# A change to a kernel

A Trainium2 kernel in Tile. Each change is traced through the code before it is run; then its result is given, and at the end why.

## The inputs

From the reference program:

~~~python
D_MODEL = 1024
BATCH = 1
SEQ = 256
DEPTH = 2
HEAD_DIM = 64
ROPE_DIM = HEAD_DIM // 4
ROPE_THETA = 500000.0
Q_BLOCK = 128
LN_EPS = 1e-5
DIFF_HEADS = 4
NSA_HEADS = 8
NSA_KV_HEADS = 2
NSA_CMP_LEN = 32
NSA_CMP_STRIDE = 16
NSA_CMP_HIDDEN = 256
NSA_SEL_LEN = 64
NSA_TOPK = 8
NSA_WINDOW = 512
NSA_Q_BLOCK = 64
NSA_N_BRANCH = 3
NSA_BIG = 1e4
NEG = -1e30
FOX_HEADS = D_MODEL // HEAD_DIM
FOX_WIDTH = FOX_HEADS * HEAD_DIM
D_FF = 4 * D_MODEL
ALPHA = (2 * DEPTH) ** 0.25
BETA = (8 * DEPTH) ** -0.25
N_EVEN = (DEPTH + 1) // 2
N_ODD = DEPTH // 2
DIFF_QK = DIFF_HEADS * 2 * HEAD_DIM
DIFF_V = DIFF_HEADS * 2 * HEAD_DIM
NSA_Q = NSA_HEADS * HEAD_DIM
NSA_KV = NSA_KV_HEADS * HEAD_DIM
EVEN_SPLITS = (DIFF_QK, DIFF_QK, DIFF_V, NSA_Q, NSA_KV, NSA_KV, NSA_KV, NSA_KV, NSA_KV, NSA_KV, NSA_HEADS * NSA_N_BRANCH)
EVEN_COLS = sum(EVEN_SPLITS)
EVEN_MIX = DIFF_V + NSA_Q
ODD_SPLITS = (FOX_WIDTH, FOX_WIDTH, FOX_WIDTH, FOX_HEADS)
ODD_COLS = sum(ODD_SPLITS)
DEPTH_2 = 1
def setup_inputs(seed=0):
    out = dict(first_inputs(seed))
    for name, value in second_inputs(seed + 1).items():
        if name != "x":
            out[name + "_2"] = value
    return out
def setup_inputs(seed=0):
    import zlib
    import numpy as np
    out = dict(_drawn_inputs(seed))
    spreads = {}
    factors = {'diff_subln': 3.785,
     'nsa_pe': 3.171,
     'nsa_cmp_b1': 5.353,
     'norm1_g_2': 2.817,
     'attn_sink_2': 64.0}
    for name, (base, spread) in spreads.items():
        noise = np.random.default_rng([zlib.crc32(name.encode()), seed]).standard_normal(out[name].shape)
        drawn = base * np.exp(spread * noise) if base else spread * noise
        out[name] = __import__('jax').numpy.asarray(drawn.astype(out[name].dtype))
    for name, factor in factors.items():
        out[name] = (out[name] * factor).astype(out[name].dtype)
    return out
~~~

## The kernel

This version passes the check below. Parts that the changes do not touch are left out, as marked.

~~~python
import math
from contextlib import ExitStack
import numpy as np
import concourse.bass as bass
import concourse.tile as tile
from concourse import mybir
from concourse._compat import with_exitstack
F32 = mybir.dt.float32
F32R = mybir.dt.float32r
BF16 = mybir.dt.bfloat16
I32 = mybir.dt.int32
AF = mybir.ActivationFunctionType
ALU = mybir.AluOpType
AX = mybir.AxisListType
P = 128
S = 256
D = 1024
ALPHA = 4.0 ** 0.25
NEG = -1e30
NE = 64
def constants():
    c = {}
# ... lines 23 to 33 left out
    col = np.tile(np.arange(64), 4).astype(np.float32)
# ... lines 35 to 47 left out
    U = (np.arange(S)[:, None] <= np.arange(S)[None]).astype(np.float32)
# ... lines 49 to 63 left out
def tile_net(ctx: ExitStack, tc: tile.TileContext, a, out, dbg=None):
    nc = tc.nc
    te, ve, se, ge, sy = nc.tensor, nc.vector, nc.scalar, nc.gpsimd, nc.sync
    x_in = a["x"][0]
    def dump(name, ap):
        if dbg and name in dbg:
            sy.dma_start(dbg[name], ap)
    def bc(ap, *shape):
        return ap.to_broadcast(list(shape))
    cp = ctx.enter_context(tc.tile_pool(name="cp", bufs=1))
    PSUM = bass.MemoryType.PSUM
    pmm = ctx.enter_context(tc.tile_pool(name="pmm", bufs=2, space=PSUM))
    ptp = ctx.enter_context(tc.tile_pool(name="ptp", bufs=2, space=PSUM))
    sm = ctx.enter_context(tc.tile_pool(name="sm", bufs=4))
    xp = ctx.enter_context(tc.tile_pool(name="xp", bufs=2))
    cur = {}
    def ps(tag):
        pool = {"mm": pmm, "tp": ptp}.get(tag) or cur[tag]
        return pool.tile([P, 512], F32, tag=tag, name="ps_" + tag)
    class psum_phase:
        def __init__(self, **tags):
            self.tags = tags
        def __enter__(self):
            self.es = ExitStack()
            cur.clear()
            for t, n in self.tags.items():
                cur[t] = self.es.enter_context(tc.tile_pool(name="p" + t, bufs=n, space=PSUM))
        def __exit__(self, *e):
            self.es.close()
    ident = cp.tile([P, P], F32, name="ident")
    ge.memset(ident, 0.0)
    ge.affine_select(out=ident, in_=ident, compare_op=ALU.not_equal, fill=1.0, base=0,
                     pattern=[[-1, P]], channel_multiplier=1)
    identb = cp.tile([P, P], BF16, name="identb")
    ve.tensor_copy(identb, ident)
    eps5 = cp.tile([P, 2], F32, name="eps5")
    ve.memset(eps5[:, 0:1], 1e-5)
    ve.memset(eps5[:, 1:2], 1e-6)
    x = xp.tile([P, 2, D], F32, tag="x", name="x0")
    for tb in range(2):
        sy.dma_start(x[:, tb], x_in[tb * P:(tb + 1) * P, :])
    def const(name, shape, src=None):
        t = cp.tile(shape, F32, name="c_" + name)
        sy.dma_start(t, a[name] if src is None else src)
        return t
# ... lines 109 to 113 left out
    maskb = cp.tile([P, 2, P], BF16, name="maskb")
    ve.tensor_copy(maskb, masks)
    dense = ctx.enter_context(ExitStack())
    xtp = dense.enter_context(tc.tile_pool(name="xtp", bufs=1))
    raw = dense.enter_context(tc.tile_pool(name="raw", bufs=5))
    hlp = dense.enter_context(tc.tile_pool(name="hlp", bufs=4))
    def load(src, k, n):
        t = raw.tile([P, k, n], F32, tag="raw", name="raw")
        sy.dma_start(t, src)
        return t
    def split(v, k, n):
        h = hlp.tile([P, k, n], F32R, tag="wh", name="wh")
        l = hlp.tile([P, k, n], F32R, tag="wl", name="wl")
        se.activation(h, v, AF.Copy)
        ve.tensor_tensor(l, v, h.bitcast(F32), op=ALU.subtract)
        return h, l
    def mm3(o, xh, xl, wh, wl, start, stop):
        te.matmul(o, xh, wh, start=start, stop=False, skip_group_check=True)
        te.matmul(o, xl, wh, start=False, stop=False, skip_group_check=True)
        te.matmul(o, xh, wl, start=False, stop=stop, skip_group_check=True)
# ... lines 134 to 146 left out
    def split_T(xx, xh, xl):
        for tb in range(2):
            for q in range(2):
                b = ps("tp")
                for j in range(4):
                    te.transpose(b[:, j * P:(j + 1) * P], xx[:, tb, (4 * q + j) * P:(4 * q + j + 1) * P], ident)
                hv = xh[:, 4 * q:4 * q + 4, tb * P:(tb + 1) * P]
                bv = b.rearrange("p (j t) -> p j t", j=4)
                se.activation(hv, bv, AF.Copy)
                ve.tensor_tensor(xl[:, 4 * q:4 * q + 4, tb * P:(tb + 1) * P], bv, hv.bitcast(F32), op=ALU.subtract)
    def xT_tiles():
        xh = xtp.tile([P, 8, S], F32R, tag="xh", name="xh")
        xl = xtp.tile([P, 8, S], F32R, tag="xl", name="xl")
        return xh, xl
    lns = ctx.enter_context(ExitStack())
    lnp = lns.enter_context(tc.tile_pool(name="lnp", bufs=1))
    def load_ln(layer, i):
        g = lnp.tile([P, D], F32, tag="lng", name="lng")
        b = lnp.tile([P, D], F32, tag="lnb", name="lnb")
        sy.dma_start(g, bc(a["ln_gain"][layer, i:i + 1, :], P, D))
        sy.dma_start(b, bc(a["ln_bias"][layer, i:i + 1, :], P, D))
        return g, b
    def ln(acc, xx, gb):
        g, b = gb
        y = xp.tile([P, 2, D], F32, tag="x", name="xn")
        for tb in range(2):
            st = sm.tile([P, 2, 6], F32, tag="st", name="st")
# ... lines 174 to 177 left out
            mv = sm.tile([P, 4], F32, tag="mv", name="mv")
# ... lines 179 to 185 left out
    def mlp(xh, xl, wup, wdn, mp):
        acc = [[ps("acc") for _ in range(2)] for _ in range(2)]
        def up(c):
# ... lines 189 to 202 left out
            hh = mp.tile([P, 4, S], F32R, tag="hh", name="hh")
            hl = mp.tile([P, 4, S], F32R, tag="hl", name="hl")
            for i in range(2):
                rr = mp.tile([P, 512], F32, tag="rr", name="rr")
                sq = mp.tile([P, 512], F32, tag="sq", name="sq")
# ... lines 208 to 212 left out
            return hh, hl
        def down(c, hh, hl):
            for r in range(2):
                r0 = c * 512 + r * 256
                t = load(wdn[r0:r0 + 256, :].rearrange("(k p) f -> p k f", p=P), 2, D)
                for k in range(2):
                    fb = 2 * r + k
                    wh, wl = split(t[:, k, :].rearrange("p (a b) -> p a b", a=2), 2, 512)
                    for tb in range(2):
                        s = slice(tb * P, tb * P + P)
                        for hf in range(2):
                            mm3(acc[tb][hf], hh[:, fb, s], hl[:, fb, s], wh[:, hf, :], wl[:, hf, :],
                                c == 0 and fb == 0, c == 7 and fb == 3)
# ... lines 226 to 232 left out
        return acc
    def out_part(mh, ml, w, hf, r, pt, first, last):
        t = load(w[r * 512:(r + 1) * 512, hf * 512:(hf + 1) * 512].rearrange("(k p) f -> p k f", p=P), 4, 512)
        for h2 in range(2):
            wh, wl = split(t[:, 2 * h2:2 * h2 + 2, :], 2, 512)
            for k in range(2):
                kt = 4 * r + 2 * h2 + k
                for tb in range(2):
                    s = slice(tb * P, tb * P + P)
                    mm3(pt[tb], mh[:, kt, s], ml[:, kt, s], wh[:, k, :], wl[:, k, :],
                        first and h2 == 0 and k == 0, last and h2 == 1 and k == 1)
    def rope16(v, H, tb, ap):
        t = ap.tile([P, 8, 16], F32, tag="ropet", name="ropet")
        r = rope[:, tb]
        ge.tensor_tensor(t[:, :H, 0:8], v[:, :, 8:16], bc(r[:, None, 16:24], P, H, 8), op=ALU.mult)
        ge.tensor_tensor(t[:, :H, 8:16], v[:, :, 0:8], bc(r[:, None, 24:32], P, H, 8), op=ALU.mult)
        ge.tensor_tensor(v[:, :, 0:16], v[:, :, 0:16], bc(r[:, None, 0:16], P, H, 16), op=ALU.mult)
        ge.tensor_tensor(v[:, :, 0:16], v[:, :, 0:16], t[:, :H, :], op=ALU.add)
    def to_T(dst, src, n, tb, eng):
        b = ps("tp")
        for j in range(n):
            te.transpose(b[:, j * P:(j + 1) * P], src[:, j * P:(j + 1) * P], ident)
        bv = b[:, :n * P].rearrange("p (j t) -> p j t", j=n)
        o = dst[:, :, tb * P:(tb + 1) * P]
        if eng is se:
            se.copy(o, bv)
        else:
            ve.tensor_copy(o, bv)
    def scores(q, k0, k1, ap, extra=None):
        pt = ap.tile([P, 2, 384], F32, tag="pt", name="pt")
        l = sm.tile([P, 2, 2], F32, tag="l", name="l")
        m = sm.tile([P, 2, 4], F32, tag="m", name="m")
# ... lines 265 to 281 left out
    def p_T(pv, ap, eng):
        b = ps("tp")
        for j in range(3):
            te.transpose(b[:, j * P:(j + 1) * P], pv[:, j * P:(j + 1) * P], ident)
        t = ap.tile([P, 384], F32, tag="pT", name="pT")
        if eng is se:
            se.copy(t, b[:, :384])
        else:
            ve.tensor_copy(t, b[:, :384])
        return t
    def hl_evac(b, mh, ml):
        se.activation(mh, b, AF.Copy)
        ve.tensor_tensor(ml, b, mh.bitcast(F32), op=ALU.subtract)
    def pv_pair(b, pts, v, start):
        for tb in range(2):
            for h in range(2):
                o = b[h * 64:h * 64 + 64, tb * P:S]
                te.matmul(o, v(h, tb), pts[h][:, tb * S:tb * S + S - tb * P], start=start and tb == 0, stop=False,
                          skip_group_check=True)
    xh, xl = xT_tiles()
    split_T(x, xh, xl)
    W = a["w_in_even"][0]
    def mix_tiles(mixp):
        return (mixp.tile([P, 8, S], F32R, tag="mh", name="mh"), mixp.tile([P, 8, S], F32R, tag="ml", name="ml"))
    with ExitStack() as es:
        mh, ml = mix_tiles(es.enter_context(tc.tile_pool(name="mix0", bufs=1)))
        ap = es.enter_context(tc.tile_pool(name="at0", bufs=2))
        a1 = es.enter_context(tc.tile_pool(name="at0s", bufs=1))
        gb = load_ln(0, 0)
        pe_sb = a1.tile([32, P], F32, name="pe_sb")
        sy.dma_start(pe_sb, a["nsa_pe"][0].rearrange("j (a b) d -> (j a) (b d)", b=2))
        b1_sb = a1.tile([64, 256], F32, name="b1_sb")
        for j in range(2):
            sy.dma_start(b1_sb[32 * j:32 * j + 32, :], bc(a["nsa_cmp_b1"][0, j:j + 1, :], 32, 256))
        w2_sb = a1.tile([P, 2, 2, 64], F32, name="w2_sb")
        sy.dma_start(w2_sb, a["nsa_cmp_w2"][0].rearrange("j (k p) d -> p j k d", p=P))
        lp = a1.tile([P, 256], F32, name="lp")
        sy.dma_start(lp, bc(a["diff_lambda"][0:1].rearrange("o a b -> o (a b)"), P, 256))
        g08 = a1.tile([P, P], F32, name="g08")
        sy.dma_start(g08, bc(a["diff_subln"][0:1, :], P, P))
        ve.tensor_scalar(g08, g08, 0.8, None, op0=ALU.mult)
        lt = sm.tile([P, 2, 64], F32, tag="lt", name="lt", bufs=1)
        lpv = lp.rearrange("p (a b c) -> p a b c", a=2, b=2)
        ve.tensor_mul(lt, lpv[:, :, 0, :], lpv[:, :, 1, :])
        ls = sm.tile([P, 4], F32, tag="ls", name="ls", bufs=1)
# ... lines 327 to 330 left out
        peT = a1.tile([P, 2, 16], F32, name="peT")
# ... lines 332 to 340 left out
        for br in ("s", "w"):
            kT[br] = a1.tile([P, 2, S], F32, name="kT" + br)
            v_sb[br] = a1.tile([P, 2, P], F32, name="v" + br)
        def kv_branch(br, psrc, tb):
            kd = ap.tile([P, 2, 2, 64], F32, tag="kd", name="kd")
            ve.tensor_copy(kd, bc(psrc[:, 0:128].rearrange("p (g d) -> p g d", g=2)[:, :, None, :], P, 2, 2, 64))
            rope16(kd.rearrange("p g e d -> p (g e) d"), 4, tb, ap)
            se.copy(v_sb[br][:, tb, :], psrc[:, 128:256])
            to_T(kT[br], kd.rearrange("p g e d -> p (g e d)"), 2, tb, ve)
        CT = [a1.tile([P, 16, 2, 16], F32, name=f"CT{j}") for j in range(2)]
        ptc = [ps("s") for _ in range(2)]
        for tb in range(2):
            h = ap.tile([P, 4, 2, 64], F32, tag="hc", name="hc")
# ... lines 354 to 370 left out
        gate = a1.tile([P, 2, 24], F32, name="gate")
        for tb in range(2):
            kv_branch("w", c2[tb][:, 0:256], tb)
            se.activation(gate[:, tb], c2[tb][:, 256:280], AF.Exp, scale=-1.0)
        ve.tensor_scalar(gate, gate, 1.0, None, op0=ALU.add)
        ve.reciprocal(gate, gate)
        gv = gate.rearrange("p t (h b) -> p t h b", b=3)
        def qk_chunk(c0, scale, name):
            pt = proj(xh, xl, W, c0, 512)
            T = a1.tile([P, 4, S], F32, name=name)
            for tb in range(2):
                h = ap.tile([P, 8, 64], F32, tag="hq", name="hq")
                se.activation(h.rearrange("p h d -> p (h d)"), pt[tb], AF.Copy, scale=scale)
                rope16(h, 8, tb, ap)
                to_T(T, h.rearrange("p h d -> p (h d)"), 4, tb, ve)
            return T
# ... lines 387 to 394 left out
        hid = a1.tile([64, 256], F32, name="hid")
# ... lines 396 to 400 left out
        hidT = a1.tile([P, 2, 32], F32, name="hidT")
        hidR = a1.tile([P, 2, 2, 4, 16], F32, name="hidR")
        bv = b[:, :128].rearrange("p (k j m) -> p k j m", k=2, j=2)
# ... lines 404 to 413 left out
        vblk = a1.tile([P, 8, 64], F32, name="vblk")
        ve.tensor_tensor(vblk, bc(b2[:, None, 0:64], P, 8, 64), bc(blk[:, :, None], P, 8, 64), op=ALU.mult)
        kcs = a1.tile([32, 2, 64], F32, name="kcs")
        ve.tensor_copy(kcs, bc(b[:32, None, 0:64], 32, 2, 64))
        kct = a1.tile([32, 2, 16], F32, name="kct")
# ... lines 419 to 424 left out
        kcT = a1.tile([P, 32], F32, name="kcT")
        ve.tensor_copy(kcT, b[:, 0:32])
        pcT = a1.tile([P, S], F32, name="pcT")
        for tb in range(2):
# ... lines 429 to 433 left out
            sc = ap.tile([P, 8, 16], F32, tag="scm", name="scm")
            r = sm.tile([P, 2, 8], F32, tag="scr", name="scr")
# ... lines 436 to 448 left out
        def nsa_pair(p):
# ... lines 450 to 453 left out
            for bi, br in ((1, "s"), (2, "w")):
                pt, l = scores(qnT[:, p], kT[br][:, g], kT[br][:, g], ap)
                f = sm.tile([P, 2, 2], F32, tag="f", name="f")
# ... lines 457 to 465 left out
        def diff_head(h, ob, va):
            pt, l = scores(qaT[:, h], kaT[:, h], kaT[:, h], ap)
            f = sm.tile([P, 2, 2], F32, tag="f", name="f")
# ... lines 469 to 483 left out
        va = a1.tile([P, 2, 512], F32, name="va")
        for tb in range(2):
# ... lines 486 to 493 left out
        acc0 = [ps("mm"), ps("mm")]
        out_part(mh, ml, wo, 0, 1, acc0, True, False)
        for qb in range(2):
            sq = ap.tile([P, 512], F32, tag="osq", name="osq")
            se.activation(sq, ob[qb], AF.Square)
            r = sm.tile([P, 4], F32, tag="orr", name="orr")
# ... lines 500 to 502 left out
            on = ap.tile([P, 512], F32, tag="on", name="on")
# ... lines 504 to 512 left out
        if dbg and "mix0" in dbg:
            mt = a1.tile([P, 8, S], F32, name="mt")
            ve.tensor_add(mt, mh.bitcast(F32), ml.bitcast(F32))
            dump("mix0", mt)
        with psum_phase(acc=2):
            out_part(mh, ml, wo, 0, 0, acc0, False, True)
            acc1 = [ps("acc"), ps("acc")]
# ... lines 520 to 525 left out
    def mlp_layer(layer, x):
        gb = load_ln(layer, 1)
        xh, xl = xT_tiles()
        split_T(x, xh, xl)
        with tc.tile_pool(name="mp", bufs=2) as mp, psum_phase(acc=4):
            acc = mlp(xh, xl, a["mlp_w_up"][layer], a["mlp_w_down"][layer], mp)
            return ln(acc, x, gb)
    x = mlp_layer(0, x)
    dump("x2", x)
    if dbg and "stop2" in dbg:
        return
    bp = ctx.enter_context(tc.tile_pool(name="bp", bufs=1, side="right"))
    identr = bp.tile([P, P], F32R, name="identr")
    ve.tensor_copy(identr, ident)
    kTa = bp.tile([P, 2, 512], F32, name="kTa")
    vall = bp.tile([P, 4, P], F32, name="vall")
    nsink = bp.tile([P, 8], F32, name="nsink")
    sy.dma_start(nsink, bc(a["attn_sink_2"][0:1, :], P, 8))
    ve.tensor_scalar(nsink, nsink, -1.0, None, op0=ALU.mult)
    modrow = [bp.tile([P, 512], F32, name=f"mod{g}") for g in range(3)]
    sT = bp.tile([P, 8, 32], F32, name="sT")
    cs = bp.tile([16, 3, P], F32, name="cs")
# ... lines 548 to 557 left out
    def ada(g, wp):
        bt = wp.tile([P, 512], F32, tag="adab", name="adab")
# ... lines 560 to 564 left out
        for kt in range(8):
            t = wp.tile([P, 2048], F32, tag="adaw", name="adaw", bufs=2)
# ... lines 567 to 570 left out
        ve.tensor_tensor(modrow[g], b, bt, op=ALU.add)
    def mod_bcast(which, src, wp):
        g, i0 = which // 2, (which % 2) * 2
        h = wp.tile([P, 512], F32R, tag="mbh", name="mbh")
        l = wp.tile([P, 512], F32R, tag="mbl", name="mbl")
        se.activation(h, modrow[g], AF.Copy)
        ve.tensor_tensor(l, modrow[g], h.bitcast(F32), op=ALU.subtract)
        out = []
        for i in range(2):
            r = 32 * (i0 + i) + src
            e = bc(identr[:, r:r + 1], P, P)
            b = ps("tp")
            te.matmul(b, e, h, start=True, stop=False)
            te.matmul(b, e, l, start=False, stop=True)
            out.append(b)
        return out
    def mod_affine(isc, ish, src, gname, wp):
        A = wp.tile([P, D], F32, tag=f"A{src}", name="A")
        B = wp.tile([P, D], F32, tag=f"B{src}", name="B")
        sy.dma_start(A, bc(a[gname][0:1, :], P, D))
        for i, b in enumerate(mod_bcast(isc, src, wp)):
            s = slice(i * 512, (i + 1) * 512)
            ve.scalar_tensor_tensor(A[:, s], b, 1.0, A[:, s], op0=ALU.add, op1=ALU.mult)
        for i, b in enumerate(mod_bcast(ish, src, wp)):
            se.copy(B[:, i * 512:(i + 1) * 512], b)
        return A, B
    def rms_mod(xx, A, B, hx, wp):
        for tb in range(2):
            scr = wp.tile([P, D], F32, tag="rscr", name="rscr")
            r = sm.tile([P, 2], F32, tag="rms", name="rms")
            se.activation(scr, xx[:, tb], AF.Square, accum_out=r[:, 0:1])
            se.activation(r[:, 0:1], r[:, 0:1], AF.Sqrt, bias=eps5[:, 1:2], scale=1.0 / D)
            ve.reciprocal(r[:, 1:2], r[:, 0:1])
            ve.scalar_tensor_tensor(hx[:, tb], xx[:, tb], r[:, 1:2], A, op0=ALU.mult, op1=ALU.mult)
            ve.tensor_add(hx[:, tb], hx[:, tb], B)
    Wi = a["w_in_2"][0]
    def kv2(pt, slot, rope_fn, wp):
        for tb in range(2):
            kd = wp.tile([P, 2, 2, 64], F32, tag="kd", name="kd")
            ve.tensor_copy(kd, bc(pt[tb][:, 0:128].rearrange("p (g d) -> p g d", g=2)[:, :, None, :], P, 2, 2, 64))
            if rope_fn:
                rope_fn(kd.rearrange("p g e d -> p (g e) d"), 4, tb)
            se.copy(vall[:, 2 * slot + tb, :], pt[tb][:, 128:256])
            to_T(kTa[:, :, slot * S:(slot + 1) * S], kd.rearrange("p g e d -> p (g e d)"), 2, tb, ve)
    with tc.tile_pool(name="cx", bufs=1) as wp, psum_phase(acc=4):
        ada(0, wp)
        A, B = mod_affine(1, 0, 1, "norm1_g_2", wp)
        cx = wp.tile([P, 2, D], F32, name="cx")
        for tb in range(2):
# ... lines 620 to 626 left out
    W = a["w_in_odd"][0]
    with ExitStack() as es:
        mh, ml = mix_tiles(es.enter_context(tc.tile_pool(name="mix1", bufs=1)))
        ap = es.enter_context(tc.tile_pool(name="at1", bufs=2))
        a1 = es.enter_context(tc.tile_pool(name="at1s", bufs=1))
        gb = load_ln(1, 0)
        wf = a1.tile([P, 8, 16], F32, name="wf")
        sy.dma_start(wf, W[:, 3072:3088].rearrange("(k p) f -> p k f", p=P))
        wfh = a1.tile([P, 8, 16], F32R, name="wfh")
        wfl = a1.tile([P, 8, 16], F32R, name="wfl")
        se.activation(wfh, wf, AF.Copy)
        ve.tensor_tensor(wfl, wf, wfh.bitcast(F32), op=ALU.subtract)
        fb = a1.tile([P, 16], F32, name="fb")
        sy.dma_start(fb, bc(a["fox_f_bias"][0:1, :], P, 16))
        cum = a1.tile([P, 2, S], F32, name="cum")
# ... lines 642 to 650 left out
        z = a1.tile([P, 6, 32], F32, name="z")
# ... lines 652 to 666 left out
        for tb in range(2):
            te.matmul(cq[:16, :S], z[:, 5, tb * 16:tb * 16 + 16], cum[:, tb, :], start=tb == 0, stop=tb == 1)
        zero = a1.tile([P, S], F32, name="zero")
        ge.memset(zero, 0.0)
        CK = a1.tile([P, S], F32R, name="CK")
# ... lines 672 to 674 left out
        E = a1.tile([P, 16], F32R, name="E")
        ve.tensor_tensor(E, ident[:, 0:16], ident[:, 32:48], op=ALU.add)
        va = a1.tile([P, 2, D], F32, name="fva")
        fqT = [a1.tile([P, 4, S], F32, name=f"fq{i}") for i in range(2)]
        fkT = [a1.tile([P, 4, S], F32, name=f"fk{i}") for i in range(2)]
        for half in range(2):
            for T, c0, sc_ in ((fqT, 0, 0.125), (fkT, 1024, 1.0)):
                pt = proj(xh, xl, W, c0 + half * 512, 512)
                for tb in range(2):
                    h = ap.tile([P, 512], F32, tag="hq", name="hq")
# ... lines 685 to 689 left out
            for p4 in range(4):
                p = half * 4 + p4
                def extra(b, h):
                    e = bc(E[:, 2 * p + h:2 * p + h + 1], P, P)
                    te.matmul(b[:, 0:P], e, CK[:, 0:P], start=False, stop=False, skip_group_check=True)
                    te.matmul(b[:, P:384], e, CK, start=False, stop=False, skip_group_check=True)
                pt, l = scores(fqT[half][:, p4], fkT[half][:, p4], fkT[half][:, p4], ap, extra)
                f = sm.tile([P, 2, 2], F32, tag="f", name="f")
# ... lines 698 to 707 left out
        acc0 = [ps("mm"), ps("mm")]
        out_part(mh, ml, wo, 0, 0, acc0, True, False)
        pa.__exit__()
        with psum_phase(acc=2):
            out_part(mh, ml, wo, 0, 1, acc0, False, True)
            acc1 = [ps("acc"), ps("acc")]
# ... lines 714 to 717 left out
    with tc.tile_pool(name="ad", bufs=1) as wp:
# ... lines 719 to 725 left out
    with tc.tile_pool(name="hx", bufs=1) as wp:
        A, B = mod_affine(1, 0, 0, "norm1_g_2", wp)
        hx = wp.tile([P, 2, D], F32, name="hx")
# ... lines 729 to 731 left out
    with ExitStack() as es:
        mh, ml = mix_tiles(es.enter_context(tc.tile_pool(name="mix2", bufs=1)))
        ap = es.enter_context(tc.tile_pool(name="at2", bufs=2))
        a1 = es.enter_context(tc.tile_pool(name="at2s", bufs=1))
        pa = psum_phase(s=3, o=1)
        pa.__enter__()
        ropex = a1.tile([P, 2, 64], F32, name="ropex")
        sy.dma_start(ropex, a["ropex"])
        band = a1.tile([P, 2, 4 * S], F32, name="band")
        sy.dma_start(band, a["band"])
        rcnt = a1.tile([P, 4, S], F32, name="rcnt")
        sy.dma_start(rcnt.rearrange("p g t -> p (g t)"), bc(a["rcnt"], P, 4 * S))
        pw = a1.tile([P, 4, P], F32, name="pw")
        sy.dma_start(pw, a["pool_w_2"][0].rearrange("g c d -> c g d"))
        psc = a1.tile([4, P], F32, name="psc")
        sy.dma_start(psc, a["pool_scale_2"][0].rearrange("(g p) -> g p", p=P))
        psT = a1.tile([P, 4], F32, name="psT")
# ... lines 749 to 751 left out
        def ropex_fn(v, H, tb):
# ... lines 753 to 757 left out
            t = ap.tile([P, 2, 8, 2, 16], F32, tag="rx", name="rx")
# ... lines 759 to 765 left out
        qT = a1.tile([P, 4, S], F32, name="qT")
        pt = proj(xh, xl, Wi, 0, 512)
        for tb in range(2):
            h = ap.tile([P, 8, 64], F32, tag="hq", name="hq")
# ... lines 770 to 772 left out
        for p in range(4):
            g = p // 2
            PT = [ap.tile([P, 4, S], F32, tag=f"PT{h}", name="PT") for h in range(2)]
            for qb in range(2):
                bs = [ps("s"), ps("s")]
                m = sm.tile([P, 2], F32, tag="m2", name="m2")
                l = sm.tile([P, 3, 2], F32, tag="l2", name="l2")
                pt = ap.tile([P, 2, 512], F32, tag="pt", name="pt")
# ... lines 781 to 812 left out
        psb = a1.tile([P, 2, 512], F32, name="psb")
        pt = proj(xh, xl, Wi, 768, 512)
        for tb in range(2):
            se.copy(psb[:, tb], pt[tb])
        for g in range(4):
# ... lines 818 to 820 left out
            d = ap.tile([P, S], F32, tag="pd", name="pd")
# ... lines 822 to 827 left out
        wo = a["w_out_2"][0]
        acc0 = [ps("mm"), ps("mm")]
        out_part(mh, ml, wo, 0, 1, acc0, True, False)
        pa.__exit__()
        with psum_phase(acc=2), tc.tile_pool(name="g1p", bufs=1) as gp:
            out_part(mh, ml, wo, 0, 0, acc0, False, True)
            acc1 = [ps("acc"), ps("acc")]
            out_part(mh, ml, wo, 1, 1, acc1, True, False)
            out_part(mh, ml, wo, 1, 0, acc1, False, True)
            G1 = gp.tile([P, D], F32, name="G1")
            for i, b in enumerate(mod_bcast(2, 0, gp)):
                se.copy(G1[:, i * 512:(i + 1) * 512], b)
            x5 = xp.tile([P, 2, D], F32, tag="x", name="x5")
            for tb in range(2):
                for hf in range(2):
                    s = slice(hf * 512, (hf + 1) * 512)
                    ve.tensor_tensor(x5[:, tb, s], (acc0, acc1)[hf][tb], G1[:, s], op=ALU.mult)
                    ve.tensor_add(x5[:, tb, s], x5[:, tb, s], x[:, tb, s])
        x = x5
    moe = ctx.enter_context(ExitStack())
    mo1 = moe.enter_context(tc.tile_pool(name="mo1", bufs=1, side="right"))
    xgh = mo1.tile([P, 2, 8, P], F32R, name="xgh")
    xgl = mo1.tile([P, 2, 8, P], F32R, name="xgl")
    Rr = mo1.tile([P, 2, S], F32R, name="Rr")
    posm = mo1.tile([P, 2, NE], F32, name="posm")
    cnt = mo1.tile([1, 32], I32, name="cnt")
    iota = mo1.tile([P, 4, NE], F32, name="iota")
    ge.iota(iota, pattern=[[NE, 4], [1, NE]], base=0, channel_multiplier=0, allow_small_or_imprecise_dtypes=True)
    G2 = mo1.tile([P, D], F32, name="G2")
    acc_p = moe.enter_context(tc.tile_pool(name="pacc", bufs=4, space=PSUM))
    acc = [[acc_p.tile([P, 512], F32, tag="acc", name="acc") for _ in range(2)] for _ in range(2)]
    with ExitStack() as es:
        a1 = es.enter_context(tc.tile_pool(name="rt", bufs=1))
        A, B = mod_affine(4, 3, 0, "norm2_g_2", a1)
        for i, b in enumerate(mod_bcast(5, 0, a1)):
            se.copy(G2[:, i * 512:(i + 1) * 512], b)
        hx = a1.tile([P, 2, D], F32, name="hx2")
# ... lines 865 to 868 left out
        for tb in range(2):
# ... lines 870 to 872 left out
        wr = a1.tile([P, 8, NE], F32, name="wr")
        sy.dma_start(wr, a["w_router_2"][0].rearrange("(k p) e -> p k e", p=P))
        rb = a1.tile([P, NE], F32, name="rb")
        sy.dma_start(rb, bc(a["router_bias_2"][0:1, :], P, NE))
        wrh = a1.tile([P, 8, NE], F32R, name="wrh")
        wrl = a1.tile([P, 8, NE], F32R, name="wrl")
        se.activation(wrh, wr, AF.Copy)
        ve.tensor_tensor(wrl, wr, wrh.bitcast(F32), op=ALU.subtract)
# ... lines 881 to 886 left out
        sc = a1.tile([P, 2, NE], F32, name="rsc")
        se.activation(sc, lg[:, 0:128].rearrange("p (t e) -> p t e", t=2), AF.Sigmoid)
        bi = a1.tile([P, 2, NE], F32, name="rbi")
        ve.tensor_tensor(bi, sc, bc(rb[:, None, :], P, 2, NE), op=ALU.add)
        bg = bi.rearrange("p t (g e) -> p (t g) e", e=8)
        m = a1.tile([P, 4, 16], F32, name="rm")
        eq = a1.tile([P, 16, 8], F32, name="req")
# ... lines 894 to 901 left out
        gs = a1.tile([P, 2, 16], F32, name="rgs")
# ... lines 903 to 905 left out
        v8 = a1.tile([P, 2, 8], F32, name="rv8")
        gr = a1.tile([P, 2, 16], F32, name="rgr")
        mask = a1.tile([P, 2, NE], F32, name="rmask")
        for tb in range(2):
# ... lines 910 to 915 left out
        for tb in range(2):
            ve.max(out=v8[:, tb], in_=bi[:, tb])
            ve.match_replace(out=mask[:, tb], in_to_replace=v8[:, tb], in_values=bi[:, tb], imm_value=1e30)
        ve.tensor_scalar(mask, mask, 1e30, None, op0=ALU.is_equal)
        gt = a1.tile([P, 2, NE], F32, name="rgt")
        rs = a1.tile([P, 2], F32, name="rrs")
        ve.tensor_tensor(gt, sc, mask, op=ALU.mult)
        ve.tensor_reduce(rs, gt, axis=AX.X, op=ALU.add)
        ve.reciprocal(rs, rs)
        for tb in range(2):
# ... lines 926 to 929 left out
        mkb = a1.tile([P, 2, NE], BF16, name="mkb")
        ve.tensor_copy(mkb, mask)
        tri = a1.tile([P, P], BF16, name="tri")
        ones = a1.tile([P, P], BF16, name="ones")
        ge.memset(ones, 1.0)
        ge.affine_select(out=tri, in_=ones, compare_op=ALU.is_gt, fill=0.0, base=0, pattern=[[1, P]],
                         channel_multiplier=-1)
# ... lines 937 to 943 left out
        ve.tensor_scalar(posm, posm, 1.0, None, op0=ALU.subtract)
        cf = a1.tile([1, 32], F32, name="cf")
        ve.tensor_reduce(cf, pq[:1, 128:192].rearrange("p (a b) -> p a b", b=2), axis=AX.X, op=ALU.max)
        ve.tensor_copy(cnt, cf)
        ap = es.enter_context(tc.tile_pool(name="shp", bufs=2))
# ... lines 949 to 958 left out
        hsh = a1.tile([P, 2, S], F32R, name="hsh")
        hsl = a1.tile([P, 2, S], F32R, name="hsl")
        for tb in range(2):
            sg = ap.tile([P, S], F32, tag="ssg", name="ssg")
# ... lines 963 to 969 left out
        for k in range(2):
            wh, wl = split(t[:, k, :].rearrange("p (a b) -> p a b", a=2), 2, 512)
            for tb in range(2):
                s = slice(tb * P, tb * P + P)
                for hf in range(2):
                    mm3(acc[tb][hf], hsh[:, k, s], hsl[:, k, s], wh[:, hf, :], wl[:, hf, :], k == 0, False)
    dense.close()
    wes = ctx.enter_context(ExitStack())
    wp = wes.enter_context(tc.tile_pool(name="wp", bufs=4))
    mp = wes.enter_context(tc.tile_pool(name="mop", bufs=2))
    def expert_w(e):
        w = wp.tile([P, 2, 8, S], F32, tag="wgu", name="wgu")
        sy.dma_start(w[:, 0], a["w_gate_2"][0, e].rearrange("(p j) f -> p j f", j=8))
        sy.dma_start(w[:, 1], a["w_up_2"][0, e].rearrange("(p j) f -> p j f", j=8))
        d = wp.tile([P, 2, D], F32, tag="wd", name="wd")
        sy.dma_start(d, a["w_down_2"][0, e].rearrange("(p j) f -> p j f", j=2))
        return w, d
    def select(e0, n, r):
        sel = mp.tile([P, 2, n, NE], F32R, tag=f"sel{n}", name="sel", bufs=n // 2)
        for tb in range(2):
            ve.tensor_tensor(sel[:, tb, :n], bc(iota[:, r, None, :], P, n, NE),
                             bc(posm[:, tb, e0:e0 + n, None], P, n, NE), op=ALU.is_equal)
        return sel
    def gather(sel, n):
        xe = mp.tile([P, 8, n * NE], F32, tag=f"xe{n}", name="xe", bufs=n // 2)
        N = n * NE
        for j2 in range(4):
            b = ps("tp")
            for j in range(2):
                o = b[:, j * S:j * S + N]
                for tb in range(2):
                    rhs = sel[:, tb, :n].rearrange("p e s -> p (e s)")
                    te.matmul(o, xgh[:, tb, 2 * j2 + j, :], rhs, start=tb == 0, stop=False)
                    te.matmul(o, xgl[:, tb, 2 * j2 + j, :], rhs, start=False, stop=tb == 1)
            bv = b.rearrange("p (j n) -> p j n", j=2)[:, :, :N]
            if j2 % 2:
                se.copy(xe[:, 2 * j2:2 * j2 + 2, :N], bv)
            else:
                ve.tensor_copy(xe[:, 2 * j2:2 * j2 + 2, :N], bv)
        return xe
    def pair(e0, sel, xe, q, W):
        b = ps("tp")
        for tb in range(2):
            te.matmul(b[:, tb * S:(tb + 1) * S], sel[:, tb, 2 * q:2 * q + 2].rearrange("p e s -> p (e s)"), Rr[:, tb, :],
                      start=True, stop=True)
        bv = b.rearrange("p (t n) -> p t n", t=2)
        sT_ = mp.tile([P, 2, P], F32R, tag="selT", name="selT")
        se.activation(sT_, bv[:, :, 0:P], AF.Copy)
        gsl = mp.tile([P, 1], F32, tag="gsl", name="gsl")
        for h in range(2):
            hs = slice(64 * h, 64 * h + 64)
            gvw = bv[hs, :, P:S].rearrange("p t (l e) -> p t l e", l=2)[:, :, :, e0 + h]
            ve.tensor_reduce(gsl[hs], gvw, axis=AX.XY, op=ALU.add)
        gu = ps("mm")
        for j in range(8):
            for h in range(2):
                te.matmul(gu[64 * h:64 * h + 64, :], xe[:, j, (2 * q + h) * NE:(2 * q + h + 1) * NE], W[h][0][:, :, j, :],
                          start=j == 0, stop=j == 7, skip_group_check=True)
        sg = mp.tile([P, S], F32, tag="sg", name="sg")
        se.activation(sg, gu[:, 0:S], AF.Silu)
        hh = mp.tile([P, 2, P], F32, tag="hh2", name="hh2")
        ve.tensor_tensor(hh.rearrange("p j q -> p q j"), sg.rearrange("p (q j) -> p q j", j=2),
                         gu[:, S:512].rearrange("p (q j) -> p q j", j=2), op=ALU.mult)
        b = ps("tp")
        for j in range(2):
            te.transpose(b[:, j * P:(j + 1) * P], hh[:, j, :], ident)
        hT = mp.tile([P, 2, P], F32, tag="hT2", name="hT2")
        se.copy(hT, b[:, 0:S].rearrange("p (j n) -> p j n", j=2))
        for hf in range(2):
            y = ps("mm")
            for j in range(2):
                for h in range(2):
                    te.matmul(y[64 * h:64 * h + 64, :], hT[:, j, 64 * h:64 * h + 64],
                              W[h][1][:, j, hf * 512:(hf + 1) * 512], start=j == 0, stop=j == 1, skip_group_check=True)
            yh = mp.tile([P, 512], F32R, tag="yh", name="yh")
            yl = mp.tile([P, 512], F32R, tag="yl", name="yl")
            se.activation(yh, y, AF.Copy, scale=gsl)
            ve.scalar_tensor_tensor(yl, y, gsl, yh.bitcast(F32), op0=ALU.mult, op1=ALU.subtract)
            for tb in range(2):
                te.matmul(acc[tb][hf], sT_[:, tb, :], yh, start=False, stop=False, skip_group_check=True)
                te.matmul(acc[tb][hf], sT_[:, tb, :], yl, start=False, stop=True, skip_group_check=True)
    for quad in range(NE // 4):
        sel = select(4 * quad, 4, 0)
        xe = gather(sel, 4)
        for q in range(2):
            e0 = 4 * quad + 2 * q
            Wt = [expert_w(e0), expert_w(e0 + 1)]
            pair(e0, sel, xe, q, Wt)
            tc.no_sync_barrier()
            nv = nc.values_load(cnt[0:1, e0 // 2:e0 // 2 + 1], min_val=0, max_val=256)
            def more(r):
                if r == 4:
                    return
                with tc.If(nv > 64 * r):
                    s2 = select(e0, 2, r)
                    pair(e0, s2, gather(s2, 2), 0, Wt)
                    more(r + 1)
            more(1)
            tc.no_sync_barrier()
    wes.close()
    fin = moe.enter_context(tc.tile_pool(name="fin", bufs=2))
    fg = fin.tile([P, D], F32, tag="fg", name="fg", bufs=1)
    sy.dma_start(fg, bc(a["final_g_2"][None, :], P, D))
    for tb in range(2):
        y = fin.tile([P, D], F32, tag="fy", name="fy")
        r = sm.tile([P, 2], F32, tag="rms", name="rms")
        for hf in range(2):
            s = slice(hf * 512, (hf + 1) * 512)
            ve.tensor_tensor(y[:, s], acc[tb][hf], G2[:, s], op=ALU.mult)
            ve.tensor_add(y[:, s], y[:, s], x[:, tb, s])
        scr = fin.tile([P, D], F32, tag="fs", name="fs")
        se.activation(scr, y, AF.Square, accum_out=r[:, 0:1])
# ... lines 1082 to 1085 left out
_INS = ['x', 'ln_gain', 'ln_bias', 'mlp_w_up', 'mlp_w_down', 'w_in_even', 'w_out_even', 'diff_lambda', 'diff_subln',
# ... lines 1087 to 1090 left out
_OUTS = [((1, 256, 1024), 'float32')]
def kernel(**inputs):
# ... lines 1093 to 1100 left out
    for name, a in data.items():
        arrays[f"in_{name}_dram"] = a
        args[name] = nc.dram_tensor(f"in_{name}_dram", a.shape, _mybir.dt.from_np(a.dtype), kind="ExternalInput").ap()
    outs = []
    for i, (shape, dtype) in enumerate(_OUTS):
        dt = _mybir.dt.from_np(np.dtype(dtype))
        outs.append(nc.dram_tensor(f"out_{i}_dram", shape, dt, kind="ExternalOutput").ap())
# ... lines 1108 to 1112 left out
~~~

## The check

Each version is built for the chip and then run in the instruction-level simulator with its race detector on. The run must end, and the outputs must be finite and agree with the reference within bounds. A version can fail by a data race, a semaphore race, a deadlock, NaN or inf, wrong values, a read of memory that it has not written, or a refusal by the build. The simulator fills memory that was never written with NaN and refuses most reads of bytes that still belong to an earlier tile. Tile gives a tile its slot at its first write; tiles of one tag take their slots in the order in which the code first writes them, while other ready work may be reordered; a deadlock over slots is found when the kernel is built.

## Change 1, to the kernel above

~~~diff
--- before.py
+++ after.py
@@ -115,8 +115,8 @@
     ve.tensor_copy(maskb, masks)
     dense = ctx.enter_context(ExitStack())
     xtp = dense.enter_context(tc.tile_pool(name="xtp", bufs=1))
-    raw = dense.enter_context(tc.tile_pool(name="raw", bufs=5))
-    hlp = dense.enter_context(tc.tile_pool(name="hlp", bufs=4))
+    raw = dense.enter_context(tc.tile_pool(name="raw", bufs=4))
+    hlp = dense.enter_context(tc.tile_pool(name="hlp", bufs=3))
     def load(src, k, n):
         t = raw.tile([P, k, n], F32, tag="raw", name="raw")
         sy.dma_start(t, src)
@@ -534,7 +534,17 @@
     dump("x2", x)
     if dbg and "stop2" in dbg:
         return
-    bp = ctx.enter_context(tc.tile_pool(name="bp", bufs=1, side="right"))
+    mo1 = ctx.enter_context(tc.tile_pool(name="mo1", bufs=1, side="right"))
+    xgh = mo1.tile([P, 2, 8, P], F32R, name="xgh")
+    xgl = mo1.tile([P, 2, 8, P], F32R, name="xgl")
+    Rr = mo1.tile([P, 2, S], F32R, name="Rr")
+    posm = mo1.tile([P, 2, NE], F32, name="posm")
+    cnt = mo1.tile([1, 32], I32, name="cnt")
+    iota = mo1.tile([P, 5, NE], F32, name="iota")
+    ge.iota(iota, pattern=[[NE, 5], [1, NE]], base=0, channel_multiplier=0, allow_small_or_imprecise_dtypes=True)
+    Gm = mo1.tile([P, D], F32, name="Gm")
+    bps = ctx.enter_context(ExitStack())
+    bp = bps.enter_context(tc.tile_pool(name="bp", bufs=1, side="right"))
     identr = bp.tile([P, P], F32R, name="identr")
     ve.tensor_copy(identr, ident)
     kTa = bp.tile([P, 2, 512], F32, name="kTa")
@@ -569,10 +579,10 @@
                 te.matmul(b[32 * i:32 * i + 32, :], sT[:, kt, :], t[:, i * 512:(i + 1) * 512], start=kt == 0,
                           stop=kt == 7, skip_group_check=True)
         ve.tensor_tensor(modrow[g], b, bt, op=ALU.add)
-    def mod_bcast(which, src, wp):
+    def mod_bcast(which, src):
         g, i0 = which // 2, (which % 2) * 2
-        h = wp.tile([P, 512], F32R, tag="mbh", name="mbh")
-        l = wp.tile([P, 512], F32R, tag="mbl", name="mbl")
+        h = xgh[:, 0, 0:4].rearrange("p a b -> p (a b)")
+        l = xgl[:, 0, 0:4].rearrange("p a b -> p (a b)")
         se.activation(h, modrow[g], AF.Copy)
         ve.tensor_tensor(l, modrow[g], h.bitcast(F32), op=ALU.subtract)
         out = []
@@ -588,10 +598,10 @@
         A = wp.tile([P, D], F32, tag=f"A{src}", name="A")
         B = wp.tile([P, D], F32, tag=f"B{src}", name="B")
         sy.dma_start(A, bc(a[gname][0:1, :], P, D))
-        for i, b in enumerate(mod_bcast(isc, src, wp)):
+        for i, b in enumerate(mod_bcast(isc, src)):
             s = slice(i * 512, (i + 1) * 512)
             ve.scalar_tensor_tensor(A[:, s], b, 1.0, A[:, s], op0=ALU.add, op1=ALU.mult)
-        for i, b in enumerate(mod_bcast(ish, src, wp)):
+        for i, b in enumerate(mod_bcast(ish, src)):
             se.copy(B[:, i * 512:(i + 1) * 512], b)
         return A, B
     def rms_mod(xx, A, B, hx, wp):
@@ -829,38 +839,28 @@
         acc0 = [ps("mm"), ps("mm")]
         out_part(mh, ml, wo, 0, 1, acc0, True, False)
         pa.__exit__()
-        with psum_phase(acc=2), tc.tile_pool(name="g1p", bufs=1) as gp:
+        with psum_phase(acc=2):
             out_part(mh, ml, wo, 0, 0, acc0, False, True)
             acc1 = [ps("acc"), ps("acc")]
             out_part(mh, ml, wo, 1, 1, acc1, True, False)
             out_part(mh, ml, wo, 1, 0, acc1, False, True)
-            G1 = gp.tile([P, D], F32, name="G1")
-            for i, b in enumerate(mod_bcast(2, 0, gp)):
-                se.copy(G1[:, i * 512:(i + 1) * 512], b)
+            for i, b in enumerate(mod_bcast(2, 0)):
+                se.copy(Gm[:, i * 512:(i + 1) * 512], b)
             x5 = xp.tile([P, 2, D], F32, tag="x", name="x5")
             for tb in range(2):
                 for hf in range(2):
                     s = slice(hf * 512, (hf + 1) * 512)
-                    ve.tensor_tensor(x5[:, tb, s], (acc0, acc1)[hf][tb], G1[:, s], op=ALU.mult)
+                    ve.tensor_tensor(x5[:, tb, s], (acc0, acc1)[hf][tb], Gm[:, s], op=ALU.mult)
                     ve.tensor_add(x5[:, tb, s], x5[:, tb, s], x[:, tb, s])
         x = x5
     moe = ctx.enter_context(ExitStack())
-    mo1 = moe.enter_context(tc.tile_pool(name="mo1", bufs=1, side="right"))
-    xgh = mo1.tile([P, 2, 8, P], F32R, name="xgh")
-    xgl = mo1.tile([P, 2, 8, P], F32R, name="xgl")
-    Rr = mo1.tile([P, 2, S], F32R, name="Rr")
-    posm = mo1.tile([P, 2, NE], F32, name="posm")
-    cnt = mo1.tile([1, 32], I32, name="cnt")
-    iota = mo1.tile([P, 4, NE], F32, name="iota")
-    ge.iota(iota, pattern=[[NE, 4], [1, NE]], base=0, channel_multiplier=0, allow_small_or_imprecise_dtypes=True)
-    G2 = mo1.tile([P, D], F32, name="G2")
     acc_p = moe.enter_context(tc.tile_pool(name="pacc", bufs=4, space=PSUM))
     acc = [[acc_p.tile([P, 512], F32, tag="acc", name="acc") for _ in range(2)] for _ in range(2)]
     with ExitStack() as es:
         a1 = es.enter_context(tc.tile_pool(name="rt", bufs=1))
         A, B = mod_affine(4, 3, 0, "norm2_g_2", a1)
-        for i, b in enumerate(mod_bcast(5, 0, a1)):
-            se.copy(G2[:, i * 512:(i + 1) * 512], b)
+        for i, b in enumerate(mod_bcast(5, 0)):
+            se.copy(Gm[:, i * 512:(i + 1) * 512], b)
         hx = a1.tile([P, 2, D], F32, name="hx2")
         rms_mod(x, A, B, hx, a1)
         dump("hx2", hx)
@@ -974,8 +974,10 @@
                 for hf in range(2):
                     mm3(acc[tb][hf], hsh[:, k, s], hsl[:, k, s], wh[:, hf, :], wl[:, hf, :], k == 0, False)
     dense.close()
+    bps.close()
+    NB = 5
     wes = ctx.enter_context(ExitStack())
-    wp = wes.enter_context(tc.tile_pool(name="wp", bufs=4))
+    wp = wes.enter_context(tc.tile_pool(name="wp", bufs=NB))
     mp = wes.enter_context(tc.tile_pool(name="mop", bufs=2))
     def expert_w(e):
         w = wp.tile([P, 2, 8, S], F32, tag="wgu", name="wgu")
@@ -984,38 +986,44 @@
         d = wp.tile([P, 2, D], F32, tag="wd", name="wd")
         sy.dma_start(d, a["w_down_2"][0, e].rearrange("(p j) f -> p j f", j=2))
         return w, d
-    def select(e0, n, r):
-        sel = mp.tile([P, 2, n, NE], F32R, tag=f"sel{n}", name="sel", bufs=n // 2)
-        for tb in range(2):
-            ve.tensor_tensor(sel[:, tb, :n], bc(iota[:, r, None, :], P, n, NE),
-                             bc(posm[:, tb, e0:e0 + n, None], P, n, NE), op=ALU.is_equal)
+    def select(e0):
+        sel = mp.tile([P, 2, 4, NE], F32R, tag="sel", name="sel")
+        for tb in range(2):
+            ve.tensor_tensor(sel[:, tb], bc(iota[:, 0, None, :], P, 4, NE),
+                             bc(posm[:, tb, e0:e0 + 4, None], P, 4, NE), op=ALU.is_equal)
+        return sel
+    def select2(e0, r):
+        sel = mp.tile([P, 2, 4, NE], F32R, tag="sel", name="selo")
+        for tb in range(2):
+            for i in range(2):
+                ve.tensor_tensor(sel[:, tb, 2 * i:2 * i + 2], bc(iota[:, r + i, None, :], P, 2, NE),
+                                 bc(posm[:, tb, e0:e0 + 2, None], P, 2, NE), op=ALU.is_equal)
         return sel
     def gather(sel, n):
-        xe = mp.tile([P, 8, n * NE], F32, tag=f"xe{n}", name="xe", bufs=n // 2)
-        N = n * NE
+        xe = mp.tile([P, 8, n * NE], F32, tag="xe", name="xe")
         for j2 in range(4):
             b = ps("tp")
             for j in range(2):
-                o = b[:, j * S:j * S + N]
+                o = b[:, j * S:(j + 1) * S]
                 for tb in range(2):
-                    rhs = sel[:, tb, :n].rearrange("p e s -> p (e s)")
+                    rhs = sel[:, tb].rearrange("p e s -> p (e s)")
                     te.matmul(o, xgh[:, tb, 2 * j2 + j, :], rhs, start=tb == 0, stop=False)
                     te.matmul(o, xgl[:, tb, 2 * j2 + j, :], rhs, start=False, stop=tb == 1)
-            bv = b.rearrange("p (j n) -> p j n", j=2)[:, :, :N]
+            bv = b.rearrange("p (j n) -> p j n", j=2)
             if j2 % 2:
-                se.copy(xe[:, 2 * j2:2 * j2 + 2, :N], bv)
+                se.copy(xe[:, 2 * j2:2 * j2 + 2], bv)
             else:
-                ve.tensor_copy(xe[:, 2 * j2:2 * j2 + 2, :N], bv)
+                ve.tensor_copy(xe[:, 2 * j2:2 * j2 + 2], bv)
         return xe
-    def pair(e0, sel, xe, q, W):
+    def stage_a(e0, sel, xe, q, W, sfx=""):
         b = ps("tp")
         for tb in range(2):
             te.matmul(b[:, tb * S:(tb + 1) * S], sel[:, tb, 2 * q:2 * q + 2].rearrange("p e s -> p (e s)"), Rr[:, tb, :],
                       start=True, stop=True)
         bv = b.rearrange("p (t n) -> p t n", t=2)
-        sT_ = mp.tile([P, 2, P], F32R, tag="selT", name="selT")
+        sT_ = mp.tile([P, 2, P], F32R, tag="selT" + sfx, name="selT", bufs=1 if sfx else 2)
         se.activation(sT_, bv[:, :, 0:P], AF.Copy)
-        gsl = mp.tile([P, 1], F32, tag="gsl", name="gsl")
+        gsl = mp.tile([P, 1], F32, tag="gsl" + sfx, name="gsl")
         for h in range(2):
             hs = slice(64 * h, 64 * h + 64)
             gvw = bv[hs, :, P:S].rearrange("p t (l e) -> p t l e", l=2)[:, :, :, e0 + h]
@@ -1025,15 +1033,17 @@
             for h in range(2):
                 te.matmul(gu[64 * h:64 * h + 64, :], xe[:, j, (2 * q + h) * NE:(2 * q + h + 1) * NE], W[h][0][:, :, j, :],
                           start=j == 0, stop=j == 7, skip_group_check=True)
-        sg = mp.tile([P, S], F32, tag="sg", name="sg")
+        sg = mp.tile([P, S], F32, tag="sg", name="sg", bufs=1)
         se.activation(sg, gu[:, 0:S], AF.Silu)
-        hh = mp.tile([P, 2, P], F32, tag="hh2", name="hh2")
+        hh = mp.tile([P, 2, P], F32, tag="hh2" + sfx, name="hh2", bufs=1 if sfx else 2)
         ve.tensor_tensor(hh.rearrange("p j q -> p q j"), sg.rearrange("p (q j) -> p q j", j=2),
                          gu[:, S:512].rearrange("p (q j) -> p q j", j=2), op=ALU.mult)
+        return sT_, gsl, hh
+    def stage_b(sT_, gsl, hh, W, sfx=""):
         b = ps("tp")
         for j in range(2):
             te.transpose(b[:, j * P:(j + 1) * P], hh[:, j, :], ident)
-        hT = mp.tile([P, 2, P], F32, tag="hT2", name="hT2")
+        hT = mp.tile([P, 2, P], F32, tag="hT2", name="hT2", bufs=1)
         se.copy(hT, b[:, 0:S].rearrange("p (j n) -> p j n", j=2))
         for hf in range(2):
             y = ps("mm")
@@ -1048,24 +1058,46 @@
             for tb in range(2):
                 te.matmul(acc[tb][hf], sT_[:, tb, :], yh, start=False, stop=False, skip_group_check=True)
                 te.matmul(acc[tb][hf], sT_[:, tb, :], yl, start=False, stop=True, skip_group_check=True)
-    for quad in range(NE // 4):
-        sel = select(4 * quad, 4, 0)
-        xe = gather(sel, 4)
-        for q in range(2):
-            e0 = 4 * quad + 2 * q
-            Wt = [expert_w(e0), expert_w(e0 + 1)]
-            pair(e0, sel, xe, q, Wt)
-            tc.no_sync_barrier()
-            nv = nc.values_load(cnt[0:1, e0 // 2:e0 // 2 + 1], min_val=0, max_val=256)
-            def more(r):
-                if r == 4:
-                    return
-                with tc.If(nv > 64 * r):
-                    s2 = select(e0, 2, r)
-                    pair(e0, s2, gather(s2, 2), 0, Wt)
-                    more(r + 1)
-            more(1)
-            tc.no_sync_barrier()
+    NP = NE // 2
+    W = {}
+    def load_w(e):
+        if e < NE:
+            W.setdefault(e // 2, []).append(expert_w(e))
+    def overflow(n, nv):
+        e0 = 2 * n
+        with tc.If(nv > 64):
+            sel = select2(e0, 1)
+            xe = gather(sel, 4)
+            st = stage_a(e0, sel, xe, 0, W[n], "o")
+            stage_b(*st, W[n], "o")
+            with tc.If(nv > 128):
+                st = stage_a(e0, sel, xe, 1, W[n], "o")
+                stage_b(*st, W[n], "o")
+            with tc.If(nv > 192):
+                sel = select2(e0, 3)
+                xe = gather(sel, 4)
+                st = stage_a(e0, sel, xe, 0, W[n], "o")
+                stage_b(*st, W[n], "o")
+    for e in range(NB):
+        load_w(e)
+    sels = {0: select(0)}
+    xes = {0: gather(sels[0], 4)}
+    st = stage_a(0, sels[0], xes[0], 0, W[0])
+    for n in range(NP):
+        stage_b(*st, W[n])
+        if n + 1 < NP:
+            q = (n + 1) // 2
+            st = stage_a(2 * n + 2, sels[q], xes[q], (n + 1) % 2, W[n + 1])
+        if n % 2 == 0 and n + 2 < NP:
+            q = n // 2 + 1
+            sels[q] = select(4 * q)
+            xes[q] = gather(sels[q], 4)
+        tc.no_sync_barrier()
+        nv = nc.values_load(cnt[0:1, n:n + 1], min_val=0, max_val=256)
+        overflow(n, nv)
+        tc.no_sync_barrier()
+        load_w(2 * n + NB)
+        load_w(2 * n + 1 + NB)
     wes.close()
     fin = moe.enter_context(tc.tile_pool(name="fin", bufs=2))
     fg = fin.tile([P, D], F32, tag="fg", name="fg", bufs=1)
@@ -1075,7 +1107,7 @@
         r = sm.tile([P, 2], F32, tag="rms", name="rms")
         for hf in range(2):
             s = slice(hf * 512, (hf + 1) * 512)
-            ve.tensor_tensor(y[:, s], acc[tb][hf], G2[:, s], op=ALU.mult)
+            ve.tensor_tensor(y[:, s], acc[tb][hf], Gm[:, s], op=ALU.mult)
             ve.tensor_add(y[:, s], y[:, s], x[:, tb, s])
         scr = fin.tile([P, D], F32, tag="fs", name="fs")
         se.activation(scr, y, AF.Square, accum_out=r[:, 0:1])
~~~

### Trace

**Step 1. Hunks in order.**
- `raw` goes 5 to 4, `hlp` goes 4 to 3.
- `mo1` (xgh, xgl, Rr, posm, cnt, iota, Gm) opens before `bp`, both on the right; iota has 5 rows; `bp` gets its own stack `bps`.
- `mod_bcast` takes h and l from views of xgh and xgl.
- `g1p` goes; G1 and G2 become `Gm`.
- `bps.close()` follows `dense.close()`; `wp` has 5 buffers.
- `select2` is new; `sel` and `xe` have one shape and one tag each.
- `pair` becomes `stage_a` and `stage_b`, with "o" tags for overflow; `sg` and `hT2` have one buffer.
- The loop is pipelined over 32 pairs, and the weights are loaded ahead.
- The tail reads Gm.

**Step 2. Fewer dense buffers: can a slot wait on itself?** In `out_part` one raw tile serves two `split` calls, and each wh/wl pair is consumed by `mm3` before the next is needed. `down` holds one raw and one pair. Three pairs and four raws cover both. The bodies of `proj` and `up` are left out; no printed line holds more than one such tile across another request.

**Step 3. Scratch in xgh.** `h = xgh[:, 0, 0:4].rearrange("p a b -> p (a b)")` covers 4*128 = 512 contiguous F32R elements, the shape of the old mbh tile and of modrow[g]. ScalarE writes h and VectorE writes l, both in SBUF; TensorE reads them as the moving operand with 512 columns, one PSUM bank. The next call overwrites h after the matmuls of the preceding call, and Tile tracks that write-after-read on one tile.

Could the real contents of xgh be destroyed? The last call is `mod_bcast(5, 0)` in the router block, issued before `rms_mod(x, A, B, hx, a1)`. The gathered operand derives from that hx, so its writer (in left-out lines) comes after. Lines that read xgh before it is refilled do not appear.

**Step 4. Gm for both gates.** Gm is first written by two copies of 512 columns before x5. Both halves are read by `ve.tensor_tensor(x5[:, tb, s], ...)`. The router block then rewrites both halves from `mod_bcast(5, 0)`, ordered behind those reads by the tile's history. The final multiply therefore reads the second contents, which is G2.

**Step 5. Closing bp.** Its tiles are identr, kTa, vall, nsink, modrow, sT and cs. identr and modrow are last used in `mod_bcast(5, 0)`. The expert code transposes with `ident`, which lives in `cp`. On the right side bp lies above mo1 and nothing opens above it, so the stack order holds.

**Step 6. Space in the dense phases.** mo1 takes 8192+8192+2048+512+128+1280+4096 = 24448 bytes. The visible raw tile is 8192 bytes and a wh/wl pair is 8192, so the reduced pools give back 16384. At the end of the third attention block g1p also held G1 4096 plus mbh and mbl 4096. That is 24576 against 24448, so the old peak there is not exceeded. The fox block gains about 8 KiB. Its visible pools come to about 194 KiB beside `cp` and `sm`, whose contents are partly left out, so an exact total cannot be formed.

**Step 7. Space in the expert phase.** wp is 5*(16384+8192) = 122880. mop is sel 4096, xe 16384, selT 2048, selTo 1024, sg 1024, hh2 2048, hh2o 1024, hT2 1024, yh and yl 8192, and small gsl tiles: 36864 plus about 128. With mo1 24448 and xp 16384 the sum is near 200700 bytes, leaving about 12 KB below 208 KiB for cp, sm and the like. The cp tiles seen are small, among them ident 512, identb 256, maskb 512, a masks source and rope. The remainder is in left-out lines; the visible part fits, provided that `lns` was closed in a left-out line.

**Step 8. Weight slots.** Initially experts 0 to 4 load: W[0]=[0,1], W[1]=[2,3], W[2]=[4].
- n=0: stage_b uses W[0], stage_a uses W[1], overflow uses W[0]; then loads 5 and 6 take the slots of 0 and 1, whose last use precedes them. W[2]=[4,5].
- n=1: stage_a uses W[2], complete. Loads 7 and 8 follow overflow(1), replacing 2 and 3.
- n=15: stage_a uses W[16]=[32,33]; 33 was loaded at n=14 (2*14+5).
- n=29 loads 63; `if e < NE` stops 64. n=30 uses W[31]=[62,63], and n=31 only stage_b and overflow.

No load waits on a tile whose last reader comes later in the code.

**Step 9. sel and xe, two slots each.** At n=0, stage_a(1) is the last reader of sels[0], then sels[1] is made in the other slot, and overflow's selo takes the freed one. At n=1, sels[1] must survive for pair 3; selo has the other slot. In the r=3 branch a second selo needs the first one's slot, whose last reader is the stage_a with q=1 just above. At n=2, stage_a(3) ends sels[1] before sels[2] is made. xe follows the same order. At n=30, `n + 2 < NP` is false, so no seventeenth quad is made.

**Step 10. State carried across overflow.** selT, gsl and hh2 of pair n+1 are live while overflow(n) runs. Its tiles use selTo, gslo and hh2o, and each selTo/hh2o ends in the following stage_b. sg and hT2 are consumed inside one stage, so one buffer does not close a cycle. yh and yl end with the acc matmuls.

**Step 11. Indices.** stage_a(2n+2) with q=(n+1)//2 and column pair (n+1)%2 gives expert 4q+2((n+1)%2) = 2n+2, as required by `e0 + h`. In select2 row pair i compares with iota row r+i for experts e0 and e0+1. With r=1, q=0 covers positions 64–127, q=1 covers 128–191; r=3, q=0 covers 192–255. Row 4 exists because iota has five rows. All four expert rows of sel are written for both tb, so `gather` reads nothing unwritten. The conditions 64, 128 and 192 match the old ones.

**Step 12. PSUM.** pmm 2, ptp 2 and pacc 4 make 8 banks. Each stage's tp and mm tiles are evacuated before the next is needed. In gather, the second half's `start` clears bits of the bank after the first half has finished, which the Trainium skill's account of clearing bits but not data permits. acc was opened by the shared expert's `k == 0` start, and every later matmul there has start=False, so summing continues.

**Step 13. Weighing.** No certain fault was met. The riskiest new access is the scratch use of xgh, closed by `mod_bcast(5, 0)` standing before `rms_mod(x, A, B, hx, a1)`. What remains open is unseen space use, possibly a build refusal. The forecast is a pass.

Verdict before the run: it passes the check (chance of passing: 83 in 100).

### Result

The version deadlocked.

~~~text
DeadlockException: Deadlock detected!
Tile selo_7986 (needed by I-7985, BassTileConditionalBlock from kernel.py::1068) is waiting for a slot of tag 'sel' of pool 'mop' (bufs=2); only 1 of that tag's slots is held (by sel_7926), but this control-flow block can't start until as many are free as its body uses.
If the tiles on a line above must be live at the same time, raise bufs= for their tag or give some of them another tag.
  line 1140, in kernel: with _tile.TileContext(nc) as tc:
~~~

## Trying a fix

The conditional block needs its `sel` slots free before it starts, and the message finds one of the tag's two held by sel_7926. The body of `with tc.If(nv > 64):` writes two `selo` tiles, one from `select2(e0, 1)` and one from the nested `select2(e0, 3)`, so it asks for both slots. At n=0 `select(4 * q)` has already made sels[1], which pairs 2 and 3 read only after overflow(0): 2 wanted, 1 free. The change set this off by letting overflow share the tag. Tag `xe` has the same counts: two in the body, two buffers, xes[1] live. Each block must write at most one of each. Two more buffers cost 2048+8192 bytes of the roughly 12 KB that step 7 leaves for cp, sm and the like; making the 192 branch a sibling costs none.

~~~diff
--- before.py
+++ after.py
@@ -1074,9 +1074,9 @@
                 st = stage_a(e0, sel, xe, 1, W[n], "o")
                 stage_b(*st, W[n], "o")
-            with tc.If(nv > 192):
-                sel = select2(e0, 3)
-                xe = gather(sel, 4)
-                st = stage_a(e0, sel, xe, 0, W[n], "o")
-                stage_b(*st, W[n], "o")
+        with tc.If(nv > 192):
+            sel = select2(e0, 3)
+            xe = gather(sel, 4)
+            st = stage_a(e0, sel, xe, 0, W[n], "o")
+            stage_b(*st, W[n], "o")
     for e in range(NB):
         load_w(e)
~~~

Each outer block now writes one `sel` and one `xe` tile, while the pipeline holds one slot of each and leaves the other free. The second block can take the slot that the first releases. A count above 192 is also above 64, so the arithmetic stays the same, and no space is added. The open risks are the space total in left-out lines and a later fault that the deadlock hid; both weigh less than the recounted slots. Chance of passing: 85 in 100.

The patched version passed the check.

The run confirms that the patched version builds and passes, though it was not run on a chip. It cures the fault and keeps the pipeline, but gives up the nesting, so `nv > 192` is tested for every pair. "Each block must write at most one of each" holds only while both tags stay shared with two buffers each, and at n=30 and n=31 the pipeline holds no slot. No run tested the `xe` half alone.

## Why change 1 failed

What decides the case is that a `tc.If` body claims its slots as a whole before it starts, nested branches included, and cannot reuse a slot whose last reader comes after the block. The passing kernel was protected by `tag=f"sel{n}"` and `tag=f"xe{n}"` with `bufs=n // 2`: overflow used 'sel2' and 'xe2', with one slot each that nothing outside held, while the quad's tiles used 'sel4' and 'xe4'.

On a chip. The build stops while the instructions are being ordered, so no program exists and nothing reaches a chip.

The trace in hindsight. Step 9 failed. It says of n=0 that "overflow's selo takes the freed one", of n=1 that "sels[1] must survive for pair 3; selo has the other slot" and that in the r=3 branch "a second selo needs the first one's slot, whose last reader is the stage_a with q=1 just above". That assumed slots are handed out tile by tile inside the block, as in straight-line code, where the build asks for the whole body's slots at its start.

"xe follows the same order" fails for the same reason. Step 10 checked the "o" tags of selT, gsl and hh2 but did not ask why sel and xe had none. The patched version still shares both tags and passes, so sharing was not by itself the fault: each of its two outer blocks asks for one slot of each. Step 13 inherits the error where it leaves only unseen space use open. The itemised byte sums in steps 6 and 7 and the weight indices in step 8 recount correctly.

To carry over. When tiles used inside a `tc.If` are moved onto a tag shared with tiles prefetched before it and read after it, count the slots of that tag that the whole body uses, nested branches included and at most the tag's `bufs`, and check that they fit beside the tiles held across the block.
